# A change to a kernel

A Trainium2 kernel in raw Bass. Each change is traced through the code before it is run; then its result is given, and at the end why.

## The inputs

From the reference program:

~~~python
D_MODEL = 1024
BATCH = 1
SEQ = 1024
DEPTH = 1
D_RNN = 512
N_RNN_BLOCKS = 8
RNN_BLOCK = D_RNN // N_RNN_BLOCKS
CONV_WIDTH = 4
LRU_C = 8.0
N_HEADS = 8
HEAD_DIM = 64
D_ATTN = N_HEADS * HEAD_DIM
N_IDX_HEADS = 8
IDX_DIM = 64
MAX_TOPK = 256
Q_BLOCK = 128
D_MIX = D_RNN + D_ATTN
SPLITS = (D_RNN, D_RNN, D_ATTN, HEAD_DIM, HEAD_DIM, D_ATTN, N_IDX_HEADS * IDX_DIM, IDX_DIM, N_IDX_HEADS)
D_IN = sum(SPLITS)
EPS = 1e-6
kernel_name = "hymba_rglru_dsa_adaln_block"
_drawn_inputs = setup_inputs
def setup_inputs(seed: int = 0) -> dict:
    key = jax.random.key(seed)
    ks = jax.random.split(key, 16)
    f32 = jnp.float32
    x = jax.random.normal(ks[0], (BATCH, SEQ, D_MODEL), f32)
    c = jax.random.normal(ks[1], (BATCH, D_MODEL), f32)
    norm_g = 1.0 + 0.02 * jax.random.normal(ks[2], (DEPTH, D_MODEL), f32)
    ada_w = jax.random.normal(ks[3], (DEPTH, D_MODEL, 3 * D_MODEL), f32) * (0.5 * D_MODEL ** -0.5)
    ada_b = 0.02 * jax.random.normal(ks[4], (DEPTH, 3 * D_MODEL), f32)
    w_in = jax.random.normal(ks[5], (DEPTH, D_MODEL, D_IN), f32) * (D_MODEL ** -0.5)
    conv_w = jax.random.normal(ks[6], (DEPTH, CONV_WIDTH, D_RNN), f32) * (CONV_WIDTH ** -0.5)
    conv_b = 0.02 * jax.random.normal(ks[7], (DEPTH, D_RNN), f32)
    lru_wx = jax.random.normal(ks[8], (DEPTH, N_RNN_BLOCKS, RNN_BLOCK, RNN_BLOCK), f32) * (RNN_BLOCK ** -0.5)
    lru_bx = 0.02 * jax.random.normal(ks[9], (DEPTH, D_RNN), f32)
    lru_wa = jax.random.normal(ks[10], (DEPTH, N_RNN_BLOCKS, RNN_BLOCK, RNN_BLOCK), f32) * (RNN_BLOCK ** -0.5)
    lru_ba = 0.02 * jax.random.normal(ks[11], (DEPTH, D_RNN), f32)
    a_c = jax.random.uniform(ks[12], (DEPTH, D_RNN), f32, 0.9, 0.999)
    a0 = a_c ** (1.0 / LRU_C)
    lru_a = jnp.log(a0) - jnp.log1p(-a0)
    w_out = jax.random.normal(ks[13], (DEPTH, D_MIX, D_MODEL), f32) * (D_MIX ** -0.5)
    final_g = 1.0 + 0.02 * jax.random.normal(ks[14], (D_MODEL,), f32)
    return {"x": x, "c": c, "norm_g": norm_g, "ada_w": ada_w, "ada_b": ada_b, "w_in": w_in,
            "conv_w": conv_w, "conv_b": conv_b, "lru_wx": lru_wx, "lru_bx": lru_bx,
            "lru_wa": lru_wa, "lru_ba": lru_ba, "lru_a": lru_a, "w_out": w_out, "final_g": final_g}
def setup_inputs(seed=0):
    import zlib
    import numpy as np
    out = dict(_drawn_inputs(seed))
    spreads = {}
    factors = {'norm_g': 8.0, 'conv_b': 3.405, 'lru_bx': 39.484, 'lru_ba': 41.867, 'final_g': 8.875}
    for name, (base, spread) in spreads.items():
        noise = np.random.default_rng([zlib.crc32(name.encode()), seed]).standard_normal(out[name].shape)
        drawn = base * np.exp(spread * noise) if base else spread * noise
        out[name] = __import__('jax').numpy.asarray(drawn.astype(out[name].dtype))
    for name, factor in factors.items():
        out[name] = (out[name] * factor).astype(out[name].dtype)
    return out
~~~

## The kernel

This version passes the check below. Parts that the changes do not touch are left out, as marked.

~~~python
from contextlib import ExitStack
import concourse.bass as bass
from concourse import mybir
F32 = mybir.dt.float32
F32R = mybir.dt.float32r
BF16 = mybir.dt.bfloat16
I32 = mybir.dt.int32
P = 128
S = 1024
D = 1024
KC = D // P
NT = S // P
HALF = 512
HD = 64
NH = 8
D_RNN = 512
CT = D_RNN // P
CONV = 4
LRU_C = 8.0
TOPK = 256
EPS = 1e-6
BIG = 3.0e38
MOD_GROUPS = [(0, 3), (3, KC)]
SEARCH_BITS = 31
UNROLL = 5
COL = dict(xr=0, gr=512, q=1024, kv=1536, ga=1664, qi=2176, kiwi=2688)
D_IN = 2760
TILES = [("kiwi", 0, 72)] + [("qi", p, P) for p in range(4)]
for _ct in range(CT):
    TILES += [("xr", _ct, P), ("gr", _ct, P)]
TILES += [("ga", _ct, P) for _ct in range(3)]
TILES += [("kv", 0, P), ("gate", 0, P)] + [("q", p, P) for p in range(4)] + [("ga", 3, P)]
NJ = len(TILES)
J = {(kind, n): j for j, (kind, n, _) in enumerate(TILES)}
SLAB = {}
for _j, (_kind, _n, _w) in enumerate(TILES):
    if _kind != "gate":
        SLAB[_j] = len(SLAB)
SLAB_TILE = {w: j for j, w in SLAB.items()}
NW = len(SLAB)
PICK = [2, 7, 6, 5, 4, 3]
EARLY = 2
ACT_COLS = (1, 2, 3)
EARLY_UNIT = 17
SEARCHES_PER_TILE = 4
UNITS = [(i, h) for a, b in ((7, 2), (6, 3), (5, 4)) for h in range(NH) for i in (a, b)]
def keys_of(i):
    return (i + 1) * P
SCORE_OFF = {i: sum(keys_of(t) for t in range(2, i)) for i in range(2, NT)}
BIAS_OFF = {i: sum(keys_of(t) for t in range(i)) for i in range(NT)}
RAW_KINDS = ("kiwi", "qi", "ga", "kv", "q")
RAW_USE = [j for j, t in enumerate(TILES) if t[0] in RAW_KINDS]
HALVES = [j for j in RAW_USE if TILES[j][0] != "ga"]
QS = [j for j in RAW_USE if TILES[j][0] in ("qi", "q")]
ATT = [1, 0, 7, 6, 5, 4, 3, 2]
LAG_T = 1
LAG_PV = LAG_T + 2
LAG_O = LAG_T + 3
LAG_Y = LAG_T + 10
LAG_OUT = LAG_T + 12
LAST_STEP = 64 + LAG_OUT
MASK_STEPS = {2 * n + 1: PICK.index(i) for n, i in enumerate(ATT[2:])}
OUT_START = 17
PIECES = {g: [2 * (g - OUT_START), 2 * (g - OUT_START) + 1] for g in range(OUT_START, 2 * OUT_START - LAG_OUT)}
PIECES.update({g: [g - LAG_OUT] for g in range(2 * OUT_START - LAG_OUT, LAST_STEP)})
LATE_TILE = J["ga", 2]
def overlap_order():
    order = []
    ks = [(j, k) for j in range(J["xr", 0], LATE_TILE) for k in range(KC)]
    due = []
    done = 0
    for u in range(len(UNITS)):
        upto = min(len(ks), LEAD + (len(ks) - LEAD) * (u + 1) // (len(UNITS) - LAG))
        while done < upto:
            j, k = ks[done]
            kind, ct, _ = TILES[j]
            order.append(("kstep", j, k))
            done += 1
            if k == KC - 1 and kind == "xr":
                due += [(u + t // 2, "conv", ct, t) for t in range(CONV)]
            if k == KC - 1 and kind == "gr":
# ... lines 82 to 85 left out
        order.append(("idx", u))
    return order + [d[1:] for d in due]
RNN_STEPS = (5, 6, 7)
LAG = 0
LEAD = 8
OVERLAP = overlap_order()
SLOT = {}
# ... lines 93 to 98 left out
def pt_ring():
    uses = {}
    for g in range(LAST_STEP + 1):
        if g >= LAG_Y and (g - LAG_Y) % 8 == 0 and (g - LAG_Y) // 8 < NT:
            uses["Y", (g - LAG_Y) // 8, 0] = len(uses)
        if LAG_T <= g < 64 + LAG_T:
            i = ATT[(g - LAG_T) // 8]
            for b in range((keys_of(i) + HALF - 1) // HALF):
                uses["T", g - LAG_T, b] = len(uses)
    return uses
PT_USE = pt_ring()
def use_t(use):
    return sum(what == "T" and u < use for (what, n, b), u in PT_USE.items())
def last_t(g):
    return max(u for (what, n, b), u in PT_USE.items() if what == "T" and n == g)
PT_BY_USE = {u: key for key, u in PT_USE.items()}
def layer_kernel(nc, x, small, ada_w, ada_b, w_tiles, lru_wx, lru_wa, w_out, final_g, out):
    ALU = mybir.AluOpType
    ACT = mybir.ActivationFunctionType
    X = mybir.AxisListType.X
    with ExitStack() as ctx:
        def sem(name):
            return ctx.enter_context(nc.semaphore(name))
# ... lines 122 to 124 left out
        def region(size):
            at = free[0]
            free[0] += size
            assert free[0] <= end, (free[0], end)
            return at
        def sb(name, at, shape, dt=F32):
            t = nc.alloc_sbuf_tensor_at(name, shape, dt, offset=at)
            return t
        R_H = region(65536)
        ada = [sb(f"ada{k}", R_H + 8192 * k, [P, 2048]) for k in range(KC)]
# ... lines 135 to 139 left out
        R_W = region(24576)
# ... lines 141 to 147 left out
        R_Q = region(32768)
# ... lines 149 to 151 left out
        R_K = region(8192)
        key_hi = sb("key_hi", R_K, [P, S], F32R)
        key_lo = sb("key_lo", R_K + 4096, [P, S], F32R)
        R_V = region(4096)
        lru_w = sb("lru_w", R_V, [P, 2, CT, P])
        v_pair = sb("v_pair", R_V, [P, NT, P], F32R)
        R_S = region(4 * sum(keys_of(i) for i in range(2, NT)))
# ... lines 159 to 163 left out
        R_B = region(2 * sum(keys_of(i) for i in range(NT)))
# ... lines 165 to 168 left out
        R_R = region(12288)
# ... lines 170 to 185 left out
        R_YR = region(16384)
        R_GA = region(16384)
        xt = sb("xt", R_YR, [P, KC, S])
        yr = sb("yr", R_YR, [P, CT, S])
        yr_lo = sb("yr_lo", R_YR, [P, CT, S], F32R)
        ga = sb("ga", R_GA, [P, 4, S])
        R_G = region(4096)
        rnn = {}
# ... lines 194 to 207 left out
        def tiny(n, dt=F32):
            used[0] += n
            assert used[0] <= 224
            t = tinies[:, used[0] - n:used[0]]
            return t if dt == F32 else t.bitcast(dt)
        c_act = tiny(KC)
        ss = tiny(NT)
# ... lines 215 to 220 left out
        poly = tiny(12)
        lim = cst[:, 0:6]
        neg_thr = poly[:, 0:6]
        w_idx = tiny(NT * NH)
        nK = tiny(6)
        cnt = tiny(6)
        thr = tiny(6)
        cand = tiny(6)
        sign = tiny(6)
        pick = tiny(6)
        bit = tiny(6, I32)
        negmax = tiny(3)
        rsum = tiny(NH * 2)
        rinv = tiny(2)
        ssq = tiny(4)
        psum = [ctx.enter_context(nc.psum_tensor(f"bank{b}", [P, HALF], F32)) for b in range(8)]
# ... lines 237 to 290 left out
        counted_e = sem("counted_e")
        cand_a = sem("cand_a")
        cand_b = sem("cand_b")
        count_a = sem("count_a")
        count_b = sem("count_b")
        counted = sem("counted")
        narrowed = sem("narrowed")
        thr_ok = sem("thr_ok")
        compared = sem("compared")
# ... lines 300 to 332 left out
        def bank(b, w=HALF):
            return psum[b][:, 0:w]
        def prob_of(g):
            return (prob[0], prob[1], prob_late if g >= 16 else prob_early)[g % 3]
        def f32(ap):
            return ap.bitcast(F32)
        block = ctx.enter_context(nc.Block())
        @block.sync
        def _(sp):
            def load_slab(w):
                kind, n, width = TILES[SLAB_TILE[w]]
                c0 = COL[kind] + n * P
                if w >= 2:
                    sp.wait_ge(w_split, w - 1)
                src = w_tiles[:, KC * c0:KC * (c0 + width)].rearrange("p (k c) -> p k c", k=KC)
                sp.dma_start(w_raw[w % 2][:, :, 0:width], src).then_inc(w_in_s[w % 2], 16)
# ... lines 349 to 362 left out
            for j in range(NJ):
# ... lines 364 to 373 left out
                if kind in ("qi", "q"):
                    sp.wait_ge(halves_ok, halves)
                    e, o = 2 * n, 2 * n + 1
                    for dst, src in ((qs[0:64, e, :], half_hi[0:64, :]), (qs[64:128, e, :], half_lo[0:64, :]),
                                     (qs[64:128, o, :], half_hi[64:128, :]), (qs[0:64, o, :], half_lo[64:128, :])):
                        sp.dma_start(f32(dst), f32(src)).then_inc(stacked, 16)
                if kind == "ga" and n == 1:
                    sp.wait_ge(slot_done, len(SLOT))
                    sp.dma_start(ada_g[:, :, :], ada_w[:, 2 * D:3 * D].rearrange("(k p) n -> p k n", p=P)
# ... lines 383 to 409 left out
        def _(pool):
            chained = [0]
            def link(ins):
                chained[0] += 1
                ins.then_inc(pool_c, 1)
                pool.wait_ge(pool_c, chained[0])
# ... lines 416 to 426 left out
            def split_slab(w):
                pool.wait_ge(w_in_s[w % 2], 16 * (w // 2 + 1))
                width = TILES[SLAB_TILE[w]][2]
                if w >= 2:
                    pool.wait_ge(proj_done, SLAB_TILE[w - 2] + 1)
                src, hi, lo = (t[w % 2][:, :, 0:width] for t in (w_raw, w_hi, w_lo))
                link(nc.gpsimd.tensor_scalar(hi, src, 1.0, None, ALU.mult))
                nc.gpsimd.tensor_tensor(lo, src, f32(hi), ALU.subtract).then_inc(w_split, 1)
            def causal(i):
                d = score_sb[:, SCORE_OFF[i] + i * P:SCORE_OFF[i] + keys_of(i)]
                nc.gpsimd.affine_select(out=d, in_=d, compare_op=ALU.is_ge, fill=-BIG, base=0,
                                        pattern=[[-1, P]], channel_multiplier=1).then_inc(masked, 1)
            split_slab(0)
            split_slab(1)
            stacks = 0
            for j in range(NJ):
# ... lines 443 to 449 left out
                if kind == "gr":
# ... lines 451 to 454 left out
                    nc.gpsimd.tensor_tensor(gr, gr, tg, ALU.mult).then_inc(rnn_pool, 1)
                if (kind, n) in [("xr", ct) for ct in range(1, CT)] + [("ga", 0)]:
                    ct = J[kind, n] // 2 - J["xr", 0] // 2 - 1
                    th, sq = rnn["th"][:, :], rnn["s"][:, :]
# ... lines 459 to 464 left out
                    nc.gpsimd.tensor_tensor(yr[:, ct, :], yr[:, ct, :], rnn["gr"][:, :], ALU.mult).then_inc(rnn_done, 1)
                if (kind, n) == ("ga", 0):
                    pool.wait_ge(summed, len(UNITS))
                    for i in PICK[EARLY:]:
                        causal(i)
                    for i in (0, 1):
                        b = bias_sb[:, BIAS_OFF[i]:BIAS_OFF[i] + keys_of(i)]
                        link(nc.gpsimd.memset(b, 0.0))
                        nc.gpsimd.affine_select(out=b, in_=b, compare_op=ALU.is_ge, fill=BIG, base=i * P,
                                                pattern=[[-1, keys_of(i)]], channel_multiplier=1).then_inc(bias01_ok, 1)
                if kind in RAW_KINDS:
# ... lines 476 to 483 left out
                if kind in ("qi", "q"):
# ... lines 485 to 489 left out
                    nc.gpsimd.tensor_tensor(half_lo[:, :], raw[:, :], f32(half_hi[:, :]), ALU.subtract).then_inc(halves_ok, 1)
                if kind == "ga":
                    link(nc.gpsimd.tensor_scalar(raw[:, :], raw[:, :], 0.5, 0.5, ALU.mult, ALU.add))
                    nc.gpsimd.tensor_tensor(ga[:, n, :], ga[:, n, :], raw[:, :], ALU.mult).then_inc(ga_ok, 1)
                if kind == "gate":
                    pool.wait_ge(evac_done, j + 1)
# ... lines 496 to 500 left out
            def split_yr(ti):
                i = ATT[ti]
                pool.wait_ge(yr_hi_ok, ti + 1)
                t = slice(i * P, (i + 1) * P)
                nc.gpsimd.tensor_tensor(yr_lo[:, :, t], yr[:, :, t], f32(yr_hi[ti % 2][:, :, :]), ALU.subtract).then_inc(yr_ok, 1)
# ... lines 506 to 519 left out
        def _(act):
# ... lines 521 to 533 left out
            for k in range(KC):
                act.wait_ge(h_full, k + 1)
                nc.scalar.activation(h_hi[:, k, :], xt[:, k, :], ACT.Copy).then_inc(h_hi_ok, 1)
            def evacuate(j, parts=(0, 1)):
                kind, n, width = TILES[j]
                act.wait_ge(proj_done, j + 1)
                b0, b1 = proj_ps[j % 2]
                if kind in RAW_KINDS:
                    r = RAW_USE.index(j)
                    if r:
                        last = RAW_USE[r - 1]
                        if TILES[last][0] == "ga":
                            act.wait_ge(ga_ok, TILES[last][1] + 1)
                        else:
                            act.wait_ge(halves_ok, HALVES.index(last) + 1)
                    if kind == "qi" and n == 0:
                        act.wait_ge(wi_ps, 1)
                    if kind == "q" and n == 0:
                        act.wait_ge(v_ps, 1)
                        act.wait_ge(gate_ok, 1)
                if kind == "xr" and n:
                    act.wait_ge(conv_ok, CONV * n)
                    act.wait_ge(rnn_pool, 4 * n - 2)
                if kind == "gr" and n:
                    act.wait_ge(rnn_done, n)
                if kind in ("ga", "gate") and n == 0:
                    act.wait_ge(rnn_done, CT)
                if kind == "kv":
                    act.wait_ge(slot_done, len(SLOT))
                if kind in ("qi", "q") and QS.index(j):
                    act.wait_ge(stacked, 64 * QS.index(j))
                dst, off = {"xr": (xp, CONV - 1), "gr": (rnn["gr"], 0), "gate": (gate_bc, 0)}.get(kind, (raw, 0))
                for part in parts:
                    src = psum[(b0, b1)[part]]
                    t = slice(part * HALF, (part + 1) * HALF)
                    if kind == "kv":
                        nc.scalar.activation(key_hi[0:64, t], src[0:64, :], ACT.Copy, scale=-1.0)
                        nc.scalar.activation(raw[0:64, t], src[0:64, :], ACT.Copy, scale=-1.0)
                        ins = nc.scalar.activation(raw[64:128, t], src[64:128, :], ACT.Copy)
                    elif kind == "ga":
                        nc.scalar.activation(ga[:, n, t], src[:, :], ACT.Copy)
                        ins = nc.scalar.activation(raw[:, t], src[:, :], ACT.Tanh, scale=0.5)
                    else:
                        if kind == "kiwi":
                            nc.scalar.activation(key_hi[0:64, t], src[0:64, :], ACT.Copy)
                        if kind in ("qi", "q"):
                            nc.scalar.activation(half_hi[:, t], src[:, :], ACT.Copy)
                        ins = nc.scalar.activation(dst[0:width, off + part * HALF:off + (part + 1) * HALF], src[0:width, :], ACT.Copy)
                if parts[-1] == 1:
                    ins.then_inc(evac_done, 1)
            evacuate(0)
            act.wait_ge(wi_ps, 1)
            nc.scalar.activation(w_idx[:, :], psum[4][:, 0:NT * NH], ACT.Copy, scale=NH ** -0.5).then_inc(wi_ok, 1)
            for j in range(1, J["xr", 0]):
                evacuate(j)
            def take_sign(c):
                i = PICK[c]
                sc = score_sb[:, SCORE_OFF[i]:SCORE_OFF[i] + keys_of(i)]
                act.wait_ge(sign_ok, 1 if c < EARLY else 2)
                nc.scalar.activation(sc, sc, ACT.Copy, scale=sign[:, c:c + 1]).then_inc(signed, 1)
            def sum_signs(c, to):
                i = PICK[c]
                return nc.scalar.activation(to, score_sb[:, SCORE_OFF[i]:SCORE_OFF[i] + keys_of(i)], ACT.Sign,
                                            bias=cand[:, c:c + 1], scale=-1.0, accum_out=cnt[:, c:c + 1])
            def early_search(e):
                act.wait_ge(cand_e, e + 1)
                if e == 0:
                    act.wait_ge(signed, 1)
                sum_signs(1, junk_early[PICK[1]]).then_inc(count_e, 1)
            relus = 0
            for o in OVERLAP:
                if o[0] == "kstep" and o[2] == KC - 1 and TILES[o[1]][0] != "ga":
                    evacuate(o[1])
                if o[0] == "idx":
                    i, h = UNITS[o[1]]
                    slot = SLOT[o]
                    n = keys_of(i)
                    act.wait_ge(slot_done, slot + 1)
                    if relus >= 2:
                        act.wait_ge(summed, relus - 1)
                    dst = relu_sb[relus % 2]
                    for c in range(0, n, HALF):
                        w = min(HALF, n - c)
                        ins = nc.scalar.activation(dst[:, c:c + w], psum[4 + 2 * (slot % 2) + c // HALF][:, 0:w], ACT.Relu, scale=HD ** -0.5)
                    ins.then_inc(slot_free, 1)
                    relus += 1
                    if o[1] == EARLY_UNIT + 1:
                        take_sign(1)
                    if o[1] > EARLY_UNIT:
                        early_search(o[1] - EARLY_UNIT - 1)
                if o[0] == "gates":
                    ct = o[1]
                    if ct == 0:
                        act.wait_ge(stacked, 16 * 16)
                    else:
                        act.wait_ge(rnn_pool, 4 * ct)
                    for g in (0, 1):
                        slot = SLOT[o + (g,)]
                        act.wait_ge(slot_done, slot + 1)
                        dst = rnn["gx"] if g == 0 else rnn["a"]
                        for c in range(2):
                            ins = nc.scalar.activation(dst[:, c * HALF:(c + 1) * HALF], bank(4 + 2 * (slot % 2) + c), ACT.Sigmoid,
                                                       bias=sm[:, 52 + 4 * g + ct:53 + 4 * g + ct])
                        ins.then_inc(slot_free, 1)
                if o[0] == "silu":
                    act.wait_ge(conv_ok, CONV * (o[1] + 1))
                    nc.scalar.activation(tg, rnn["gr"][:, :], ACT.Sigmoid).then_inc(act_rnn, 1)
                if o[0] == "decay":
                    ct = o[1]
                    act.wait_ge(slot_free, SLOT["gates", ct, 1] + 1)
                    if ct:
                        act.wait_ge(rnn_dve, 3 * ct)
                    nc.scalar.activation(rnn["th"][:, :], rnn["a"][:, :], ACT.Tanh, scale=cst[:, 12 + ct:13 + ct]).then_inc(act_rnn, 1)
                    act.wait_ge(act_rnn, 4 * ct + 2)
                    nc.scalar.activation(rnn["a"][:, :], rnn["a"][:, :], ACT.Exp, scale=cst[:, 8 + ct:9 + ct]).then_inc(act_rnn, 1)
                if o[0] == "root":
                    nc.scalar.activation(rnn["s"][:, :], rnn["th"][:, :], ACT.Sqrt).then_inc(act_rnn, 1)
            for e in range(len(UNITS) - EARLY_UNIT - 1, SEARCH_BITS):
                early_search(e)
            def search(n):
                act.wait_ge(cand_a, n + 1)
                sum_signs(2, junk[PICK[2]]).then_inc(count_a, 1)
                act.wait_ge(cand_b, n + 1)
                sum_signs(3, junk[PICK[3]]).then_inc(count_b, 1)
            searches = 0
            for j in range(J["gr", CT - 1] + 1, NJ):
                if j < LATE_TILE - 1:
                    evacuate(j)
                    continue
                if j == LATE_TILE - 1:
                    take_sign(2)
                    take_sign(3)
                    act.wait_ge(signed, 3)
                for n in range(SEARCHES_PER_TILE if j >= LATE_TILE else 1):
                    if searches < SEARCH_BITS:
                        search(searches)
                        searches += 1
                    if n == 0 and TILES[j][:2] == ("q", 0):
                        act.wait_ge(v_ps, 1)
                        nc.scalar.activation(v_raw[:, :, :], psum[6][:, :].rearrange("p (c d) -> p c d", d=HD), ACT.Copy)
                        nc.scalar.activation(v_pair[:, :, 0:HD], psum[6][:, :].rearrange("p (c d) -> p c d", d=HD), ACT.Copy).then_inc(v_evac, 1)
                    if n == SEARCHES_PER_TILE - 2 or j == LATE_TILE - 1:
                        evacuate(j, (0,))
                evacuate(j, (1,))
            for n in range(searches, SEARCH_BITS):
                search(n)
            def compare(place):
                c = MASK_STEPS[sorted(MASK_STEPS)[place]]
                i = PICK[c]
                n = keys_of(i)
                t = bias_sb[:, BIAS_OFF[i]:BIAS_OFF[i] + n]
                nc.scalar.activation(t, score_sb[:, SCORE_OFF[i]:SCORE_OFF[i] + n], ACT.Sign, bias=neg_thr[:, c:c + 1],
                                     scale=sign[:, c:c + 1]).then_inc(compared, 1)
                act.wait_ge(compared, place + 1)
                nc.scalar.activation(above[i][:, :], t, ACT.Relu, accum_out=cnt[:, c:c + 1]).then_inc(above_ok, 1)
            act.wait_ge(thr_ok, 2)
            compare(0)
            def yr_half(ti):
                i = ATT[ti]
                if ti >= 2:
                    act.wait_ge(out_ps, 2 * (ti - 1))
                nc.scalar.activation(yr_hi[ti % 2][:, :, :], yr[:, :, i * P:(i + 1) * P], ACT.Copy).then_inc(yr_hi_ok, 1)
            masks = 0
            for g in range(LAST_STEP + 1):
                if g >= LAG_Y and (g - LAG_Y) % 8 == 0 and (g - LAG_Y) // 8 < NT:
# ... lines 699 to 744 left out
                for o in PIECES.get(g, ()):
# ... lines 746 to 748 left out
                    act.wait_ge(x1_ok, 2 * ti + half + 1)
                    if ti and not half:
                        act.wait_ge(rstd1_ok, ti)
                    if ti + half:
# ... lines 753 to 759 left out
        def _(dve):
            chained = [0]
            def link(ins):
                chained[0] += 1
                ins.then_inc(dve_c, 1)
                dve.wait_ge(dve_c, chained[0])
            dve.wait_ge(small_in, 16)
            link(nc.vector.tensor_scalar(cst[:, 16:20], sm[:, 60:64], -1.0, None, ALU.mult))
            nc.vector.tensor_tensor(cst[:, 16:20], sm[:, 60:64], cst[:, 16:20], ALU.max).then_inc(cst_ok, 1)
            dve.wait_ge(tanh_c, 1)
            link(nc.vector.scalar_tensor_tensor(c_act[:, :], c_act[:, :], 1.0, sm[:, 0:8], ALU.add, ALU.mult))
            nc.vector.tensor_scalar(c_act[:, :], c_act[:, :], 0.5, None, ALU.mult).then_inc(c_ok, 1)
            dve.wait_ge(exp_a, 1)
            e, s1, s2 = poly[:, 0:4], poly[:, 4:8], poly[:, 8:12]
            link(nc.vector.tensor_scalar(s1, e, 2.0, None, ALU.add))
            link(nc.vector.reciprocal(s1, s1))
            link(nc.vector.tensor_tensor(s1, s1, e, ALU.mult))
            link(nc.vector.tensor_tensor(s2, s1, s1, ALU.mult))
            link(nc.vector.tensor_scalar(e, s2, 1.0 / 19, None, ALU.mult))
            for n in (17, 15, 13, 11, 9, 7, 5, 3):
                link(nc.vector.scalar_tensor_tensor(e, e, 1.0 / n, s2, ALU.add, ALU.mult))
            link(nc.vector.scalar_tensor_tensor(e, e, 1.0, s1, ALU.add, ALU.mult))
            link(nc.vector.tensor_scalar(s1, sm[:, 60:64], -1.0, 0.0, ALU.mult, ALU.max))
            link(nc.vector.scalar_tensor_tensor(s1, e, 2.0, s1, ALU.mult, ALU.add))
            nc.vector.tensor_scalar(cst[:, 8:12], s1, -LRU_C, None, ALU.mult)
            nc.vector.tensor_scalar(cst[:, 12:16], s1, LRU_C / 2, None, ALU.mult).then_inc(cst_ok, 1)
            dve.wait_ge(ident_ok, 1)
            nc.vector.tensor_tensor(fold[:, :], ident[:, 0:HD], ident[:, HD:P], ALU.add).then_inc(consts_ok, 1)
            for t in range(NT):
                dve.wait_ge(rstd_ok, t + 1)
                nc.vector.tensor_scalar(x_sb[:, t, :], x_sb[:, t, :], rstd[:, t:t + 1], None, ALU.mult).then_inc(xn_ok, 1)
            for k in range(KC):
                dve.wait_ge(ada_in[k], 16)
                for n, (g0, g1) in enumerate(MOD_GROUPS):
                    v_acc, v_ada = (t[:, :].rearrange("p (b m) -> p b m", b=2)[:, :, g0 * P:g1 * P] for t in (acc, ada[k]))
                    if k == 0:
                        dve.wait_ge(c_ok, 1)
                        nc.vector.tensor_scalar(v_acc, v_ada, c_act[:, k:k + 1], None, ALU.mult).then_inc(acc_ok, 1)
                    else:
                        dve.wait_ge(acc_ok, len(MOD_GROUPS) * (k - 1) + n + 1)
                        nc.vector.scalar_tensor_tensor(v_acc, v_ada, c_act[:, k:k + 1], v_acc, ALU.mult, ALU.add).then_inc(acc_ok, 1)
            dve.wait_ge(xt_act, 2 * KC)
            for k in range(KC):
                for n, (g0, g1) in enumerate(MOD_GROUPS):
                    if k == g0:
                        dve.wait_ge(mod_ps, n + 1)
                        v_mod, v_ps, v_b = (t.rearrange("p (b k) -> p b k", b=2)[:, :, g0:g1] for t in (mod[:, :], psum[7 - n][:, 0:16], sm[:, 16:32]))
                        link(nc.vector.tensor_tensor(v_mod, v_ps, v_b, ALU.add))
                        link(nc.vector.scalar_tensor_tensor(mod[:, 8 + g0:8 + g1], mod[:, 8 + g0:8 + g1], 1.0, sm[:, 8 + g0:8 + g1], ALU.add, ALU.mult))
                nc.vector.tensor_scalar(xt[:, k, :], xt[:, k, :], mod[:, 8 + k:9 + k], mod[:, k:k + 1], ALU.mult, ALU.add).then_inc(h_full, 1)
                if k:
                    dve.wait_ge(h_hi_ok, k)
                    nc.vector.tensor_tensor(h_lo[:, k - 1, :], xt[:, k - 1, :], f32(h_hi[:, k - 1, :]), ALU.subtract).then_inc(h_lo_ok, 1)
            dve.wait_ge(h_hi_ok, KC)
            nc.vector.tensor_tensor(h_lo[:, KC - 1, :], xt[:, KC - 1, :], f32(h_hi[:, KC - 1, :]), ALU.subtract).then_inc(h_lo_ok, 1)
            dve.wait_ge(h_lo_ok, KC)
            nc.vector.memset(xp[:, 0:CONV - 1], 0.0)
            def cols(c, t):
                return t[:, c:c + 1]
            def scores(c):
                return score_sb[:, SCORE_OFF[PICK[c]]:SCORE_OFF[PICK[c]] + keys_of(PICK[c])]
            def prepare(a, b, to):
                dve.wait_ge(masked, b)
                for c in range(a, b):
                    ins = nc.vector.tensor_scalar(to[PICK[c]], scores(c), 0.0, -float(TOPK), ALU.is_ge, ALU.add, accum_out=cols(c, cnt))
                link(ins)
                link(nc.vector.tensor_scalar(pick[:, a:b], cnt[:, a:b], 0.0, None, ALU.is_ge))
                nc.vector.tensor_scalar(sign[:, a:b], pick[:, a:b], 2.0, -1.0, ALU.mult, ALU.add).then_inc(sign_ok, 1)
                for c in range(a, b):
                    n = keys_of(PICK[c])
                    ins = nc.vector.tensor_scalar(cols(c, nK), cols(c, pick), float(n - 2 * TOPK + 1), -float(n - TOPK + 1), ALU.mult, ALU.add)
                link(ins)
                for c in range(a, b):
                    if c in ACT_COLS:
                        nc.vector.tensor_scalar(cols(c, lim), cols(c, nK), 2.0, float(keys_of(PICK[c])), ALU.mult, ALU.add)
                nc.vector.memset(thr[:, a:b], 0.0)
                if a:
                    nc.vector.memset(bit[:, :], 1 << 30)
                nc.vector.memset(cand[:, a:b].bitcast(I32), 1 << 30).then_inc(cand_a if a else cand_e, 1)
                dve.wait_ge(sign_ok, 2 if a else 1)
                for c in range(a, b):
                    if c not in ACT_COLS:
                        ins = nc.vector.tensor_scalar(scores(c), scores(c), cols(c, sign), None, ALU.mult)
                if a:
                    ins.then_inc(cand_b, 1)
                    dve.wait_ge(cand_b, 1)
                else:
                    link(ins)
            def early_count(e):
                nc.vector.tensor_scalar(junk_early[PICK[0]], scores(0), cols(0, cand), cols(0, nK), ALU.is_ge, ALU.add,
                                        accum_out=cols(0, cnt)).then_inc(counted_e, 1)
            def early_update(e):
                dve.wait_ge(counted_e, e + 1)
                nc.vector.scalar_tensor_tensor(cols(0, cand), cols(0, cnt), 0.0, cols(0, cand), ALU.is_ge, ALU.mult)
                dve.wait_ge(count_e, e + 1)
                link(nc.vector.scalar_tensor_tensor(cols(1, cand), cols(1, cnt), cols(1, lim), cols(1, cand), ALU.is_le, ALU.mult))
                link(nc.vector.tensor_tensor(thr[:, 0:EARLY], thr[:, 0:EARLY], cand[:, 0:EARLY], ALU.max))
                if e < SEARCH_BITS - 1:
                    nc.vector.tensor_scalar(cand[:, 0:EARLY].bitcast(I32), thr[:, 0:EARLY].bitcast(I32), 1 << (SEARCH_BITS - 2 - e),
                                            None, ALU.bitwise_or).then_inc(cand_e, 1)
                    dve.wait_ge(cand_e, e + 2)
            dve.wait_ge(wi_ok, 1)
            sums = 0
            for o in OVERLAP:
                if o[0] == "conv":
                    ct, t = o[1:]
                    xc = rnn["xc"][:, :]
                    if t == 0:
                        dve.wait_ge(evac_done, J["xr", ct] + 1)
                        if ct:
                            dve.wait_ge(rnn_pool, 4 * ct - 3)
                        nc.vector.tensor_scalar(xc, xp[:, CONV - 1:CONV - 1 + S], sm[:, 35 + 4 * ct:36 + 4 * ct], sm[:, 48 + ct:49 + ct],
                                                ALU.mult, ALU.add).then_inc(conv_ok, 1)
                    else:
                        dve.wait_ge(conv_ok, CONV * ct + t)
                        nc.vector.scalar_tensor_tensor(xc, xp[:, t - 1:t - 1 + S], sm[:, 31 + 4 * ct + t:32 + 4 * ct + t], xc,
                                                       ALU.mult, ALU.add).then_inc(conv_ok, 1)
                if o[0] == "idx":
                    i, h = UNITS[o[1]]
                    n = keys_of(i)
                    e = o[1] - EARLY_UNIT - 1
                    if e == -1:
                        prepare(0, EARLY, junk_early)
                    if e > 0:
                        early_update(e - 1)
                    if e >= 0:
                        early_count(e)
                    dve.wait_ge(slot_free, SLOT[o] + 1)
                    dst = score_sb[:, SCORE_OFF[i]:SCORE_OFF[i] + n]
                    w = w_idx[:, i * NH + h:i * NH + h + 1]
                    src = relu_sb[sums % 2][:, 0:n]
                    if h == 0:
                        nc.vector.tensor_scalar(dst, src, w, 0.0, ALU.mult, ALU.add).then_inc(summed, 1)
                    else:
                        dve.wait_ge(summed, sums - 1)
                        nc.vector.scalar_tensor_tensor(dst, src, w, dst, ALU.mult, ALU.add).then_inc(summed, 1)
                    sums += 1
                if o[0] == "rnn":
                    ct, step = o[1:]
                    th, a, sq = (rnn[name][:, :] for name in ("th", "a", "s"))
                    if step == 0:
                        dve.wait_ge(act_rnn, 4 * ct + 4)
                        nc.vector.scalar_tensor_tensor(th, a, 1.0, th, ALU.add, ALU.mult).then_inc(rnn_dve, 1)
                    if step == 1:
                        nc.vector.scalar_tensor_tensor(sq, a, 1.0, sq, ALU.add, ALU.mult).then_inc(rnn_dve, 1)
                    if step == 2:
                        dve.wait_ge(rnn_pool, 4 * ct + 4)
                        nc.vector.tensor_tensor_scan(yr[:, ct, :], th, sq, 0.0, ALU.mult, ALU.add).then_inc(rnn_dve, 1)
            for e in range(len(UNITS) - EARLY_UNIT - 1, SEARCH_BITS):
                early_update(e - 1)
                early_count(e)
            early_update(SEARCH_BITS - 1)
            prepare(EARLY, len(PICK), junk)
            def search(it):
                first = ACT_COLS[-1] + 1
                def count(c):
                    nc.vector.tensor_scalar(junk[PICK[c]], scores(c), cols(c, cand), cols(c, nK), ALU.is_ge, ALU.add,
                                            accum_out=cols(c, cnt)).then_inc(counted, 1)
                nc.vector.tensor_scalar(bit[:, :], bit[:, :], 1, None, ALU.logical_shift_right).then_inc(narrowed, 1)
                count(first)
                dve.wait_ge(count_a, it + 1)
                nc.vector.scalar_tensor_tensor(cols(2, cand), cols(2, cnt), cols(2, lim), cols(2, cand), ALU.is_le, ALU.mult).then_inc(narrowed, 1)
                count(first + 1)
                dve.wait_ge(narrowed, it * 6 + 2)
                nc.vector.tensor_tensor(cols(2, thr), cols(2, thr), cols(2, cand), ALU.max).then_inc(narrowed, 1)
                dve.wait_ge(count_b, it + 1)
                nc.vector.scalar_tensor_tensor(cols(3, cand), cols(3, cnt), cols(3, lim), cols(3, cand), ALU.is_le, ALU.mult).then_inc(narrowed, 1)
                dve.wait_ge(narrowed, it * 6 + 3)
                nc.vector.tensor_tensor(cols(2, cand).bitcast(I32), cols(2, thr).bitcast(I32), cols(2, bit), ALU.bitwise_or).then_inc(cand_a, 1)
                dve.wait_ge(counted, it * 2 + 2)
                nc.vector.scalar_tensor_tensor(cand[:, first:], cnt[:, first:], 0.0, cand[:, first:], ALU.is_ge, ALU.mult).then_inc(narrowed, 1)
                dve.wait_ge(narrowed, it * 6 + 5)
                nc.vector.tensor_tensor(thr[:, 3:], thr[:, 3:], cand[:, 3:], ALU.max).then_inc(narrowed, 1)
                dve.wait_ge(narrowed, it * 6 + 6)
                nc.vector.tensor_tensor(cand[:, 3:].bitcast(I32), thr[:, 3:].bitcast(I32), bit[:, 3:], ALU.bitwise_or).then_inc(cand_b, 1)
                dve.wait_ge(cand_b, it + 2)
            search(0)
            with nc.vector.Fori(0, (SEARCH_BITS - 1) // UNROLL) as turn:
                for u in range(UNROLL):
                    search(turn * UNROLL + (u + 1))
            low, high, carry = (poly[:, 3 * n:3 * n + 3].bitcast(I32) for n in range(3))
            act_cols = slice(ACT_COLS[0], ACT_COLS[-1] + 1)
            found = thr[:, act_cols].bitcast(I32)
            nc.vector.tensor_scalar(low, found, 0xFFFF, None, ALU.bitwise_and)
            link(nc.vector.tensor_scalar(high, found, 16, None, ALU.logical_shift_right))
            link(nc.vector.tensor_scalar(low, low, 1, None, ALU.add))
            link(nc.vector.tensor_scalar(carry, low, 16, None, ALU.logical_shift_right))
            nc.vector.tensor_scalar(low, low, 0xFFFF, None, ALU.bitwise_and)
            link(nc.vector.tensor_tensor(high, high, carry, ALU.add))
            link(nc.vector.tensor_scalar(high, high, 16, None, ALU.logical_shift_left))
            link(nc.vector.tensor_tensor(cand[:, act_cols].bitcast(I32), high, low, ALU.bitwise_or))
            for c in ACT_COLS:
                ins = nc.vector.tensor_scalar(junk[PICK[c]], scores(c), cols(c, cand), cols(c, nK),
                                              ALU.is_ge, ALU.add, accum_out=cols(c, cnt))
            link(ins)
            link(nc.vector.scalar_tensor_tensor(cand[:, act_cols], cnt[:, act_cols], 0.0, cand[:, act_cols], ALU.is_ge, ALU.mult))
            nc.vector.tensor_tensor(thr[:, act_cols], thr[:, act_cols], cand[:, act_cols], ALU.max).then_inc(thr_ok, 1)
            dve.wait_ge(thr_ok, 1)
            nc.vector.scalar_tensor_tensor(neg_thr, thr[:, :], -1.0, sign[:, :], ALU.mult, ALU.mult).then_inc(thr_ok, 1)
            def mask(c, place):
                i = PICK[c]
                n = keys_of(i)
                t = bias_sb[:, BIAS_OFF[i]:BIAS_OFF[i] + n]
                dve.wait_ge(compared, place + 1)
                nc.vector.tensor_scalar(tie[i][:, :], t, 0.0, None, ALU.is_equal)
                dve.wait_ge(above_ok, place + 1)
                link(nc.vector.tensor_scalar(cols(c, nK), cols(c, cnt), -1.0, float(TOPK), ALU.mult, ALU.add))
                link(nc.vector.tensor_tensor_scan(rank[:, 0:n], tie[i][:, :], tie[i][:, :], 0.0, ALU.add, ALU.max))
                link(nc.vector.scalar_tensor_tensor(tie[i][:, :], rank[:, 0:n], cols(c, nK), tie[i][:, :], ALU.is_le, ALU.mult))
                nc.vector.tensor_tensor(t, above[i][:, :], tie[i][:, :], ALU.add).then_inc(chosen, 1)
            dve.wait_ge(ga_ok, 4)
            dve.wait_ge(bias01_ok, 2)
            for g in range(LAST_STEP + 1):
                if g < 64:
                    i = ATT[g // 8]
                    n = keys_of(i)
                    if g == 16:
                        dve.wait_ge(bias_ok, len(PICK))
# ... lines 978 to 998 left out
                if g % 2 == 1 and g < 16:
                    m = g // 2
                    dve.wait_ge(wo_scaled, m + 1)
                    nc.vector.tensor_scalar(wo_hi[:, m, :], wo_raw[:, m, :], 1.0, None, ALU.mult).then_inc(wo_hi_ok, 1)
                if g in MASK_STEPS:
                    mask(MASK_STEPS[g], g // 2)
# ... lines 1005 to 1013 left out
                if g >= LAG_Y and (g - LAG_Y) % 8 == 0 and (g - LAG_Y) // 8 < NT:
# ... lines 1015 to 1023 left out
                    nc.vector.tensor_tensor(ya_raw[ti % 2][:, :, :], psum[use % 2][:, :].rearrange("p (c q) -> p c q", q=P),
                                            ga[:, :, i * P:(i + 1) * P], ALU.mult).then_inc(ya_mul, 1)
                    dve.wait_ge(ya_hi_ok, ti + 1)
                    nc.vector.tensor_tensor(ya_lo[ti % 2][:, :, :], ya_raw[ti % 2][:, :, :], f32(ya_hi[ti % 2][:, :, :]), ALU.subtract).then_inc(ya_ok, 1)
# ... lines 1028 to 1036 left out
                if g >= LAG_O and (g - LAG_O) % 2 == 0 and (g - LAG_O) // 2 < 32:
# ... lines 1038 to 1048 left out
                    nc.vector.tensor_tensor(o_sb[:, pr * P:(pr + 1) * P].rearrange("p (h d) -> p h d", h=2),
                                            psum[2][:, c0:c0 + P].rearrange("p (h d) -> p h d", h=2),
                                            rinv[:, :].unsqueeze(2).to_broadcast([P, 2, HD]), ALU.mult).then_inc(o_ok, 1)
            dve.wait_ge(rstd1_ok, NT)
            dve.wait_ge(fg_in, 16)
# ... lines 1054 to 1058 left out
        def _(pe):
# ... lines 1060 to 1075 left out
            def kstep(j, k):
# ... lines 1077 to 1088 left out
                if kind == "gate":
                    for half in range(2):
                        ins = nc.tensor.matmul(bank(banks[half]), c_act[:, k:k + 1].to_broadcast([P, P]), ada_g[:, k, half * HALF:(half + 1) * HALF],
                                               start=(k == 0), stop=(k == KC - 1))
                else:
# ... lines 1094 to 1157 left out
            def wait_pt_free(use):
                what, n, _ = PT_BY_USE[use - 2]
                if what == "T":
                    pe.wait_ge(t_lo, use_t(use - 2) + 1)
                else:
                    pe.wait_ge(ya_mul, n + 1)
# ... lines 1164 to 1244 left out
def kernel(**inputs):
# ... lines 1246 to 1248 left out
    a = {k: np.asarray(v) for k, v in inputs.items()}
    def cols(v):
        return v.reshape(-1, P).T
    w3 = a["w_in"][0].reshape(KC, P, D_IN).transpose(1, 0, 2)
    spans = sorted({COL[kind] + n * P for kind, n, _ in TILES if kind != "gate"} | {D_IN})
    tiles = [w3[:, :, c0:c1].reshape(P, -1) for c0, c1 in zip(spans[:-1], spans[1:])]
    conv = a["conv_w"][0].reshape(CONV, CT, P).transpose(2, 1, 0).reshape(P, CT * CONV)
    small = [cols(a["c"][0]), cols(a["norm_g"][0]), cols(a["ada_b"][0][:2 * D]), conv, cols(a["conv_b"][0]),
             cols(a["lru_bx"][0]), cols(a["lru_ba"][0]), cols(a["lru_a"][0])]
    arrays = {
        "x": a["x"][0], "small": np.concatenate(small, axis=1), "ada_w": a["ada_w"][0], "ada_b": a["ada_b"][0],
# ... lines 1260 to 1264 left out
    args = [nc.dram_tensor(f"in_{k}", v.shape, mybir.dt.from_np(v.dtype), kind="ExternalInput").ap() for k, v in arrays.items()]
    out = nc.dram_tensor("out", (S, D), F32, kind="ExternalOutput").ap()
    layer_kernel(nc, *args, out)
    r = run_bass_kernel_spmd(nc, [{f"in_{k}": v for k, v in arrays.items()}], core_ids=[0])
    return r.results[0]["out"].reshape(1, S, D)
~~~

## The check

Each version is built for the chip and then run in the instruction-level simulator with its race detector on. The run must end, and the outputs must be finite and agree with the reference within bounds. A version can fail by a data race, a semaphore race, a deadlock, NaN or inf, wrong values, a read of memory that it has not written, or a refusal by the build. The simulator fills memory that was never written with NaN and refuses most reads of bytes that still belong to an earlier tile.

## Change 1, to the kernel above

~~~diff
--- before.py
+++ after.py
@@ -41,6 +41,7 @@
 PICK = [2, 7, 6, 5, 4, 3]
 EARLY = 2
 ACT_COLS = (1, 2, 3)
+EVAC_UNIT = 47
 EARLY_UNIT = 17
 SEARCHES_PER_TILE = 4
 UNITS = [(i, h) for a, b in ((7, 2), (6, 3), (5, 4)) for h in range(NH) for i in (a, b)]
@@ -621,6 +622,8 @@
                         take_sign(1)
                     if o[1] > EARLY_UNIT:
                         early_search(o[1] - EARLY_UNIT - 1)
+                    if o[1] == EVAC_UNIT:
+                        evacuate(J["ga", 0])
                 if o[0] == "gates":
                     ct = o[1]
                     if ct == 0:
@@ -658,7 +661,6 @@
             searches = 0
             for j in range(J["gr", CT - 1] + 1, NJ):
                 if j < LATE_TILE - 1:
-                    evacuate(j)
                     continue
                 if j == LATE_TILE - 1:
                     take_sign(2)
@@ -834,7 +836,8 @@
                         nc.vector.tensor_scalar(cols(c, lim), cols(c, nK), 2.0, float(keys_of(PICK[c])), ALU.mult, ALU.add)
                 nc.vector.memset(thr[:, a:b], 0.0)
                 if a:
-                    nc.vector.memset(bit[:, :], 1 << 30)
+                    nc.vector.memset(bit[:, 0:1], 1 << 30)
+                    nc.vector.memset(bit[:, 1:2], 1 << 29)
                 nc.vector.memset(cand[:, a:b].bitcast(I32), 1 << 30).then_inc(cand_a if a else cand_e, 1)
                 dve.wait_ge(sign_ok, 2 if a else 1)
                 for c in range(a, b):
@@ -910,33 +913,37 @@
                 early_count(e)
             early_update(SEARCH_BITS - 1)
             prepare(EARLY, len(PICK), junk)
+            bits = bit[:, 0:2]
+            drop = bit[:, 2:6]
+            def as_bits(a, b):
+                return cand[:, a:b].bitcast(I32)
             def search(it):
                 first = ACT_COLS[-1] + 1
                 def count(c):
                     nc.vector.tensor_scalar(junk[PICK[c]], scores(c), cols(c, cand), cols(c, nK), ALU.is_ge, ALU.add,
                                             accum_out=cols(c, cnt)).then_inc(counted, 1)
-                nc.vector.tensor_scalar(bit[:, :], bit[:, :], 1, None, ALU.logical_shift_right).then_inc(narrowed, 1)
                 count(first)
                 dve.wait_ge(count_a, it + 1)
-                nc.vector.scalar_tensor_tensor(cols(2, cand), cols(2, cnt), cols(2, lim), cols(2, cand), ALU.is_le, ALU.mult).then_inc(narrowed, 1)
+                if not isinstance(it, int):
+                    dve.wait_ge(narrowed, it * 4)
+                nc.vector.scalar_tensor_tensor(drop[:, 0:1], cols(2, cnt), cols(2, lim), bits[:, 0:1], ALU.is_gt, ALU.mult).then_inc(narrowed, 1)
                 count(first + 1)
-                dve.wait_ge(narrowed, it * 6 + 2)
-                nc.vector.tensor_tensor(cols(2, thr), cols(2, thr), cols(2, cand), ALU.max).then_inc(narrowed, 1)
+                dve.wait_ge(narrowed, it * 4 + 1)
+                nc.vector.scalar_tensor_tensor(as_bits(2, 3), drop[:, 0:1], bits[:, 1:2], as_bits(2, 3), ALU.bitwise_or, ALU.bitwise_xor).then_inc(cand_a, 1)
                 dve.wait_ge(count_b, it + 1)
-                nc.vector.scalar_tensor_tensor(cols(3, cand), cols(3, cnt), cols(3, lim), cols(3, cand), ALU.is_le, ALU.mult).then_inc(narrowed, 1)
-                dve.wait_ge(narrowed, it * 6 + 3)
-                nc.vector.tensor_tensor(cols(2, cand).bitcast(I32), cols(2, thr).bitcast(I32), cols(2, bit), ALU.bitwise_or).then_inc(cand_a, 1)
+                nc.vector.scalar_tensor_tensor(drop[:, 1:2], cols(3, cnt), cols(3, lim), bits[:, 0:1], ALU.is_gt, ALU.mult).then_inc(narrowed, 1)
                 dve.wait_ge(counted, it * 2 + 2)
-                nc.vector.scalar_tensor_tensor(cand[:, first:], cnt[:, first:], 0.0, cand[:, first:], ALU.is_ge, ALU.mult).then_inc(narrowed, 1)
-                dve.wait_ge(narrowed, it * 6 + 5)
-                nc.vector.tensor_tensor(thr[:, 3:], thr[:, 3:], cand[:, 3:], ALU.max).then_inc(narrowed, 1)
-                dve.wait_ge(narrowed, it * 6 + 6)
-                nc.vector.tensor_tensor(cand[:, 3:].bitcast(I32), thr[:, 3:].bitcast(I32), bit[:, 3:], ALU.bitwise_or).then_inc(cand_b, 1)
+                nc.vector.scalar_tensor_tensor(drop[:, 2:4], cnt[:, first:], 0.0, bits[:, 0:1].to_broadcast([P, 2]), ALU.is_lt, ALU.mult).then_inc(narrowed, 1)
+                dve.wait_ge(narrowed, it * 4 + 3)
+                nc.vector.scalar_tensor_tensor(as_bits(3, 6), drop[:, 1:4], bits[:, 1:2], as_bits(3, 6), ALU.bitwise_or, ALU.bitwise_xor).then_inc(cand_b, 1)
                 dve.wait_ge(cand_b, it + 2)
+                nc.vector.tensor_scalar(bits, bits, 1, None, ALU.logical_shift_right).then_inc(narrowed, 1)
             search(0)
             with nc.vector.Fori(0, (SEARCH_BITS - 1) // UNROLL) as turn:
                 for u in range(UNROLL):
                     search(turn * UNROLL + (u + 1))
+            nc.vector.tensor_copy(thr[:, 3:], cand[:, 3:])
+            link(nc.vector.tensor_copy(cols(2, thr), cols(2, cand)))
             low, high, carry = (poly[:, 3 * n:3 * n + 3].bitcast(I32) for n in range(3))
             act_cols = slice(ACT_COLS[0], ACT_COLS[-1] + 1)
             found = thr[:, act_cols].bitcast(I32)
~~~

### Trace

1. The hunks in order.
- `EVAC_UNIT = 47` is a new constant. `UNITS` has 3 pairs x 8 heads x 2 = 48 entries, so 47 is the last index.
- In the ACT loop over `OVERLAP`, `evacuate(J["ga", 0])` now follows unit 47's relu and early search. It touches `ga[:, 0, :]`, `raw`, `proj_ps[1]` and `evac_done`.
- The later `evacuate(j)` for `j < LATE_TILE - 1` is removed.
- `bit` is seeded as column 0 = 1<<30 and column 1 = 1<<29; columns 2..5 are no longer seeded.
- `search` is rewritten with `bits = bit[:, 0:2]` and `drop = bit[:, 2:6]`. `narrowed` goes from 6 to 4 increments per trip, and `thr` is no longer updated inside.
- After the loop, two copies move `cand[:, 3:]` and `cand` column 2 into `thr`.

2. Is each tile still evacuated exactly once? The indices are kiwi 0, qi 1..4, xr/gr 5..12, ga0 13, ga1 14, ga2 15, kv 16, gate 17, q 18..21, ga3 22. The late loop runs from `J["gr", 3] + 1` = 13, and `LATE_TILE - 1` = 14, so the removed line served j = 13 alone. Inside `OVERLAP` the condition `TILES[o[1]][0] != "ga"` skips ga tiles. Tile 13 is thus evacuated once, after tile 12 and before 14, and `evac_done` keeps its counting order.

3. Can the moved evacuation block ACT for ever? It waits for `proj_done` 14, `halves_ok` for qi3, and `rnn_done` 4. With 80 ksteps, `LEAD` = 8 and `LAG` = 0, `upto` = 8 + 72(u+1)//48. gr3 ends at 64 ksteps: u = 37. ga0 ends at 72: u = 42, where `upto` = 8 + 64. ga1 ends at 80: u = 47. So ga0's projection precedes unit 47 on PE.

4. `rnn_done` 4 comes from Pool at tile ("ga", 0), with ct = 3. It needs ACT's `gates`, `silu`, `decay` and `root` for ct 3 and DVE's three `rnn` steps. If any of ACT's items stood after unit 47, the cycle would be closed. Lines 82 to 85, which give their exact units, are left out. gr3 completes at u = 37, and `RNN_STEPS = (5, 6, 7)` used as offsets would give 42, 43, 44. The DVE step needs `act_rnn` 4*ct + 4, so ACT's items must precede it in a workable order. That placement leaves three units of room; the hidden lines prevent an exact proof.

5. What else stands before Pool's fourth `rnn_done`? Pool's printed `summed` wait for 48 comes after that increment. DVE at unit 47 runs `early_update(28)`, needing `count_e` 29, then `early_count(29)`. ACT's `early_search(29)` is issued before the moved evacuation, so DVE is not starved. Only `early_search(30)` stands behind the wait; DVE meets it after all `rnn` steps. No cycle appears.

6. Are `ga` and `raw` free this early? `xt` shares `R_GA`, and its last readers ended before tile 0's projection was done. By its own name `raw` was last consumed by qi3, closed by `halves_ok`; the wait for `rnn_done` 4 closes `rnn["gx"]` on the same bytes. Could `junk_early` share these bytes? Its placement is left out. In the version before, DVE's `early_count(30)` was already unordered with this evacuation, so a shared column-0 junk would have been an existing race there. ACT's column-1 junk is the unseen remainder: `early_search(30)` now writes it after the evacuation, while Pool may read `raw`. The printed lines show no alias.

PE also gets `evac_done` 14 sooner. The evacuation signals only after its second half has been read, so the `proj_ps[1]` reuse is protected if `kstep` waits on that count; its body is left out.

7. Search values, trip 0: candidate 1<<30, bits 1<<30 and 1<<29. On failure `drop` is `is_gt` (or `is_lt`) times 1<<30, a power of two exact in fp32 and in the int32 output. The Vector engine page of the Trainium skill warns that integers are exact only below 2^24; a single set bit scaled by 0 or 1 survives regardless. Then `(drop | bits1) ^ cand` clears the failed bit and sets the next. On success it only sets the next.

Trip 15: bits are 1<<15 and 1<<14. Trip 30: bits are 1 and 0, since 1<<29 shifted 30 times is 0, so the last trip only clears a failed bit. This is the old maximum of accepted prefixes.

8. Are the operands legal? `(in0 op0 scalar) op1 in1` takes fp32 counts with int32 `bits` for arithmetic, and all int32 for the two bitwise ops. The scalar `bits[:, 1:2]` is an int32 `[P, 1]` pointer. The Trainium skill's page on DVE scalar operands says a 4-byte pointer scalar arrives as raw bits in bit-vector mode, which is what the or needs. `bits[:, 0:1].to_broadcast([P, 2])` has shape `[P, 2]`, like `drop[:, 2:4]` and `cnt[:, 4:]`. `as_bits(3, 6)` and `drop[:, 1:4]` are both three wide. Every `drop` column is written before it is read: column 0 first, then 1, then 2..3.

9. Semaphore counts for `narrowed`: trip `it` begins at 4*it, then drop0 gives +1, drop1 +2, the pair +3 and the shift +4. The waits are 4*it + 1 before the first xor and 4*it + 3 before the second. The shift of trip 0 is the fourth increment; trip 1 waits for 4 before using `bits`. Inside `Fori`, `it` is built from the register `turn`, so `isinstance(it, int)` is false and the wait is emitted; at trip 30 it is 120. Only trip 0 omits it. There the `bit` memsets precede the `cand_b` wait of `prepare`, behind a later Vector instruction's completion. The VectorE queue is strict FIFO by the skill's TensorE page.

10. Reuse hazards: column 2 of `cand` is rewritten after `count_a` it + 1; column 3 after `count_b`; columns 4 and 5 after `counted` 2*it + 2. ACT's next reads wait for `cand_a` and `cand_b` at n + 1; seeds 1, then one per trip. The shift follows `cand_b` it + 2, so the second xor has completed, and the first xor completed before it. The same wait protects `drop` from trip it + 1's writes.

11. After the loop, `cand_b` 32 has been met, so all candidate columns are final. The two copies write `thr` columns 3..5 and 2, and `link` waits before `found = thr[:, 1:4]` is read. Column 1 comes from the early search. Then `cand` is overwritten behind several links. The two copies leave columns 0 and 1 of `thr` untouched.

12. Weighing: the rewritten search is bit-equivalent and every new read is ordered. The riskiest new access is `drop[:, 0:1]` reading `bits` after the in-place shift, closed by `dve.wait_ge(narrowed, it * 4)`. The remaining doubt is the early `evacuate`, through the hidden due lines (deadlock) or hidden junk placement (race). The forecast is that the version passes.

Verdict before the run: it passes the check (chance of passing: 80 in 100).

### Result

The version passed the check.

## Why change 1 passed

A near version failed with a data race:

~~~text
RaceCondition: Single-core race (core 0)
READ(tinies_136) without proper synchronization with prior op WRITE(tinies_136) which is DVE instruction #334, but this READ is only synchronized with DVE instructions through #333.
Prior Instruction I-2658 : DVE TensorScalarPtr wait:S[cand_b]>=2 out=[dt.int32@tinies_136_set+175:[[224, 128], [1, 2]]] in=[dt.int32@tinies_136_set+175:[[224, 128], [1, 2]], 1] op0=AluOpType.logical_shift_right reverse0=False op1=AluOpType.bypass reverse1=False apply_transpose=False is_tensor_scalar_addr=False is_scalar_tensor_tensor=False is_tensor_tensor_scan=False negate_second_output=False  update:S[narrowed]++1
[cut]
~~~

From that version to this one:

~~~diff
--- before.py
+++ after.py
@@ -925,4 +925,6 @@
                 count(first)
                 dve.wait_ge(count_a, it + 1)
+                if not isinstance(it, int):
+                    dve.wait_ge(narrowed, it * 4)
                 nc.vector.scalar_tensor_tensor(drop[:, 0:1], cols(2, cnt), cols(2, lim), bits[:, 0:1], ALU.is_gt, ALU.mult).then_inc(narrowed, 1)
                 count(first + 1)
~~~

The riskiest new access is `drop[:, 0:1]` reading `bits[:, 0:1]` at the start of a trip. The trip before ends by shifting `bits` in place on the same engine. None of the older waits covers that shift: `cand_b` for `it + 2` is raised by the second xor, ahead of the shift. `count_a` answers a `cand_a` raised earlier still.

The shift alone makes the fourth `narrowed` increment, so `dve.wait_ge(narrowed, it * 4)` orders it: 4 at trip 1, 120 at trip 30. Trip 0 has no shift before it.

The near version differs only by lacking this wait. Its message names the `logical_shift_right` guarded by `wait:S[cand_b]>=2`, the shift of trip 0, with the read synchronized one Vector instruction short. The reader is cut off; it is likely trip 1's `drop[:, 0:1]`.

The deciding rule is in the Trainium skill's VectorE page: the DRAIN does not make a same-engine read-after-write safe. The message applies it. That page also says one intervening Vector operation removes the measured staleness, and `count(first)` intervenes, so harm on a chip from the near version is unproven and not run.

The trace in hindsight. The forecast was right. Step 9 decided it: four `narrowed` increments per trip, the shift as the fourth, and the `it * 4` wait before `bits` is read again; step 12 named that access. Recounted: tile 13 alone loses its old evacuation, ksteps end at units 37, 42 and 47, `cand_b` ends at 32, the last bits are 1 and 0.

Steps 4 and 5 rested on the left-out due lines, with offsets 42, 43, 44 guessed; step 6 rested on unseen junk placement and `kstep`. The pass settles both doubts for the simulator: no deadlock and no race from the earlier `evacuate`.

To carry over. When a loop is changed so that a trip's last instruction updates in place what the next trip reads first, find a wait that covers this very update, as here one that its own increment satisfies, or an explicit drain; a wait met by an earlier instruction on the same engine does not cover it.
